# Odd-layer query and gate projections: Strassen weight sums moved from DRAM scratch to accumulating SBUF chains, with the product order and evacuation rewritten

A Trainium2 kernel in Tile, reviewed for correctness before it was run.

## The reference

~~~python
import math
import jax, jax.numpy as jnp
from jax import lax
import numpy as np
D_MODEL = 2048
BATCH = 1
SEQ = 512
DEPTH = 2
CHUNK = 64
N_META = 16
D_A = D_MODEL // 2
CONV_WIDTH = 31
H_B = 8
DH_B = D_MODEL // (2 * H_B)
D_C = D_MODEL // 8
H_IDX = 16
D_IDX = 64
TOPK_MAX = 256
Q_BLOCK = 128
N_BUCKETS = 32
MAX_DISTANCE = 128
D_MIX_EVEN = D_A + H_B * DH_B
EVEN_SPLITS = (D_A, D_A, D_A, H_B * DH_B, D_C, H_B * DH_B, H_IDX * D_IDX, D_IDX, H_IDX)
P_EVEN = sum(EVEN_SPLITS)
H_C = 16
DK_C = D_MODEL // H_C
DV_C = D_MODEL // H_C
D_REC = H_C * DK_C
N_EVEN = (DEPTH + 1) // 2
N_ODD = DEPTH // 2
RMS_EPS = 1e-6
LN_EPS = 1e-5
NEG_INF = -1e30
kernel_name = 'chunk_causal_hybrid_conv_dsa_hgrn2'
def rms_norm(x, g):
    xf = x.astype(jnp.float32)
    y = xf * lax.rsqrt(jnp.mean(jnp.square(xf), -1, keepdims=True) + RMS_EPS)
    return (y * g.astype(jnp.float32)).astype(x.dtype)
def layer_norm(x, g, b):
    xf = x.astype(jnp.float32)
    mu = jnp.mean(xf, -1, keepdims=True)
    var = jnp.mean(jnp.square(xf - mu), -1, keepdims=True)
    y = (xf - mu) * lax.rsqrt(var + LN_EPS) * g.astype(jnp.float32) + b.astype(jnp.float32)
    return y.astype(x.dtype)
def split_last(a, sizes):
    out, start = [], 0
    for s in sizes:
        out.append(a[..., start:start + s])
        start += s
    return out
def chunk_ids(pos):
    return jnp.where(pos < N_META, 0, 1 + (pos - N_META) // CHUNK)
def t5_bucket(rel):
    nb = N_BUCKETS // 2
    ret = jnp.where(rel > 0, nb, 0)
    n = jnp.abs(rel)
    max_exact = nb // 2
    nf = jnp.maximum(n, 1).astype(jnp.float32)
    large = max_exact + (jnp.log(nf / max_exact) / math.log(MAX_DISTANCE / max_exact)
                         * (nb - max_exact)).astype(jnp.int32)
    large = jnp.minimum(large, nb - 1)
    return ret + jnp.where(n < max_exact, n, large)
def dsa_attention(q_lat, c, qi, ki, wi, chunk_id, rel_bias_table, topk):
    bsz, t_len = c.shape[:2]
    n_blk = -(-t_len // Q_BLOCK)
    t_pad = n_blk * Q_BLOCK
    def blocks(a):
        a = jnp.pad(a, [(0, 0), (0, t_pad - t_len)] + [(0, 0)] * (a.ndim - 2))
        return jnp.moveaxis(a.reshape((bsz, n_blk, Q_BLOCK) + a.shape[2:]), 1, 0)
    qpos = jnp.arange(t_pad, dtype=jnp.int32).reshape(n_blk, Q_BLOCK)
    qchunk = chunk_ids(qpos)
    def one_block(args):
        q_b, qi_b, wi_b, qpos_b, qchunk_b = args
        dots = jnp.einsum('bqhd,bsd->bqhs', qi_b, ki)
        score = jnp.einsum('bqh,bqhs->bqs', wi_b, jax.nn.relu(dots)).astype(jnp.float32)
        admissible = chunk_id[None, :] <= qchunk_b[:, None]
        score = jnp.where(admissible[None], score, NEG_INF)
        _, idx = lax.top_k(score, topk)
        c_sel = jax.vmap(lambda cb, ib: cb[ib])(c, idx)
        valid = chunk_id[idx] <= qchunk_b[None, :, None]
        bias = rel_bias_table[t5_bucket(idx - qpos_b[None, :, None])]
        logits = (jnp.einsum('bqhc,bqkc->bhqk', q_b, c_sel).astype(jnp.float32)
                  + jnp.moveaxis(bias, -1, 1).astype(jnp.float32))
        logits = jnp.where(valid[:, None], logits, NEG_INF)
        p = jax.nn.softmax(logits, axis=-1).astype(c.dtype)
        return jnp.einsum('bhqk,bqkc->bqhc', p, c_sel)
    out = lax.map(one_block, (blocks(q_lat), blocks(qi), blocks(wi), qpos, qchunk))
    out = jnp.moveaxis(out, 0, 1).reshape((bsz, t_pad) + out.shape[3:])
    return out[:, :t_len]
def even_mixer(hn, w_in, conv_w, conv_b, ln_g, ln_b, kv_g, w_uk, w_uv, w_out,
               rel_bias_table, chunk_id, topk):
    bsz, t_len, _ = hn.shape
    glu_v, glu_g, gate_a, q, c, gate_b, qi, ki, wi = split_last(hn @ w_in, EVEN_SPLITS)
    u = glu_v * jax.nn.sigmoid(glu_g)
    u = lax.conv_general_dilated(u, conv_w[:, None, :], (1,), [(CONV_WIDTH - 1, 0)],
                                 dimension_numbers=('NWC', 'WIO', 'NWC'),
                                 feature_group_count=D_A) + conv_b
    a_out = jax.nn.silu(layer_norm(u, ln_g, ln_b)) * jax.nn.silu(gate_a)
    c = rms_norm(c, kv_g)
    q_lat = jnp.einsum('bthd,hcd->bthc', q.reshape(bsz, t_len, H_B, DH_B), w_uk) * (DH_B ** -0.5)
    qi = qi.reshape(bsz, t_len, H_IDX, D_IDX) * (D_IDX ** -0.5)
    wi = wi * (H_IDX ** -0.5)
    o_lat = dsa_attention(q_lat, c, qi, ki, wi, chunk_id, rel_bias_table, topk)
    b_out = jnp.einsum('bthc,hcd->bthd', o_lat, w_uv).reshape(bsz, t_len, H_B * DH_B)
    b_out = b_out * jax.nn.silu(gate_b)
    return jnp.concatenate([a_out, b_out], axis=-1) @ w_out
def hgrn2_chunkwise(q, log_f, k, v):
    bsz, t_len = q.shape[:2]
    lpad = (-N_META) % CHUNK
    rpad = (-(t_len + lpad)) % CHUNK
    n_chunks = (t_len + lpad + rpad) // CHUNK
    def chunks(a):
        a = jnp.pad(a.astype(jnp.float32), ((0, 0), (lpad, rpad), (0, 0), (0, 0)))
        return a.reshape(bsz, n_chunks, CHUNK, H_C, a.shape[-1]).transpose(1, 0, 3, 2, 4)
    causal = jnp.tril(jnp.ones((CHUNK, CHUNK), dtype=bool))
    def step(state, inp):
        q_c, g_c, k_c, v_c = inp
        b = jnp.cumsum(g_c, axis=2)
        o_inter = jnp.einsum('bhtk,bhkv->bhtv', q_c * jnp.exp(b), state)
        diff = jnp.where(causal[:, :, None], b[:, :, :, None, :] - b[:, :, None, :, :], -jnp.inf)
        attn = jnp.einsum('bhtk,bhtsk,bhsk->bhts', q_c, jnp.exp(diff), k_c)
        o_intra = jnp.einsum('bhts,bhsv->bhtv', attn, v_c)
        b_last = b[:, :, -1]
        state = (jnp.exp(b_last)[..., None] * state
                 + jnp.einsum('bhsk,bhsv->bhkv', k_c * jnp.exp(b_last[:, :, None] - b), v_c))
        return state, o_inter + o_intra
    s0 = jnp.zeros((bsz, H_C, DK_C, DV_C), jnp.float32)
    _, out = lax.scan(step, s0, (chunks(q), chunks(log_f), chunks(k), chunks(v)))
    out = out.transpose(1, 0, 3, 2, 4).reshape(bsz, n_chunks * CHUNK, H_C, DV_C)
    return out[:, lpad:lpad + t_len]
def odd_mixer(hn, w_in, lb, norm_g, w_out):
    bsz, t_len, _ = hn.shape
    q, fz, i, g = split_last(hn @ w_in, (D_REC, D_REC, D_REC, D_REC))
    heads = lambda a: a.reshape(bsz, t_len, H_C, -1)
    fz = fz.astype(jnp.float32)
    log_f = jnp.logaddexp(jnp.log(lb), jnp.log1p(-lb) + jax.nn.log_sigmoid(fz))
    k = (1.0 - lb) * jax.nn.sigmoid(-fz)
    o = hgrn2_chunkwise(heads(jax.nn.silu(q)), heads(log_f), heads(k), heads(i))
    o = o * lax.rsqrt(jnp.mean(jnp.square(o), -1, keepdims=True) + RMS_EPS)
    o = o * norm_g.reshape(H_C, DV_C).astype(jnp.float32)
    o = o.reshape(bsz, t_len, D_REC).astype(hn.dtype) * jax.nn.silu(g)
    return o @ w_out
def setup_inputs(seed: int = 0) -> dict:
    key = jax.random.key(seed)
    ks = jax.random.split(key, 20)
    nrm = lambda k, shape, s: jax.random.normal(k, shape, jnp.float32) * s
    return {
        'x': nrm(ks[0], (BATCH, SEQ, D_MODEL), 1.0),
        'meta_tokens': nrm(ks[1], (N_META, D_MODEL), 1.0),
        'norm_gain': 1.0 + nrm(ks[2], (DEPTH, D_MODEL), 0.02),
        'final_norm_gain': 1.0 + nrm(ks[3], (D_MODEL,), 0.02),
        'rel_bias_table': nrm(ks[4], (N_BUCKETS, H_B), 0.5),
        'w_in_even': nrm(ks[5], (N_EVEN, D_MODEL, P_EVEN), D_MODEL ** -0.5),
        'conv_w': nrm(ks[6], (N_EVEN, CONV_WIDTH, D_A), CONV_WIDTH ** -0.5),
        'conv_b': nrm(ks[7], (N_EVEN, D_A), 0.01),
        'conv_ln_gain': 1.0 + nrm(ks[8], (N_EVEN, D_A), 0.02),
        'conv_ln_bias': nrm(ks[9], (N_EVEN, D_A), 0.01),
        'kv_norm_gain': 1.0 + nrm(ks[10], (N_EVEN, D_C), 0.02),
        'w_uk': nrm(ks[11], (N_EVEN, H_B, D_C, DH_B), D_C ** -0.5),
        'w_uv': nrm(ks[12], (N_EVEN, H_B, D_C, DH_B), D_C ** -0.5),
        'w_out_even': nrm(ks[13], (N_EVEN, D_MIX_EVEN, D_MODEL), D_MIX_EVEN ** -0.5),
        'w_in_odd': nrm(ks[14], (N_ODD, D_MODEL, 4 * D_REC), D_MODEL ** -0.5),
        'lb_logits': nrm(ks[15], (DEPTH, D_REC), 0.1),
        'rec_norm_gain': 1.0 + nrm(ks[16], (N_ODD, D_REC), 0.02),
        'w_out_odd': nrm(ks[17], (N_ODD, D_REC, D_MODEL), D_REC ** -0.5),
    }
def reference(x, meta_tokens, norm_gain, final_norm_gain, rel_bias_table, w_in_even, conv_w,
              conv_b, conv_ln_gain, conv_ln_bias, kv_norm_gain, w_uk, w_uv, w_out_even,
              w_in_odd, lb_logits, rec_norm_gain, w_out_odd):
    bsz, seq, d = x.shape
    t_len = seq + N_META
    topk = min(TOPK_MAX, seq // 4)
    h = jnp.concatenate([jnp.broadcast_to(meta_tokens.astype(x.dtype), (bsz, N_META, d)), x], axis=1)
    chunk_id = chunk_ids(jnp.arange(t_len, dtype=jnp.int32))
    lb_soft = jax.nn.softmax(lb_logits.astype(jnp.float32), axis=0)
    lower_bounds = jnp.cumsum(lb_soft, axis=0) - lb_soft[0]
    for layer in range(DEPTH):
        hn = rms_norm(h, norm_gain[layer])
        if layer % 2 == 0:
            e = layer // 2
            y = even_mixer(hn, w_in_even[e], conv_w[e], conv_b[e], conv_ln_gain[e], conv_ln_bias[e],
                           kv_norm_gain[e], w_uk[e], w_uv[e], w_out_even[e], rel_bias_table,
                           chunk_id, topk)
        else:
            o = layer // 2
            y = odd_mixer(hn, w_in_odd[o], lower_bounds[layer], rec_norm_gain[o], w_out_odd[o])
        h = h + y
    h = rms_norm(h, final_norm_gain)
    return h[:, N_META:]
_drawn_inputs = setup_inputs
def setup_inputs(seed=0):
    import zlib
    import numpy as np
    out = dict(_drawn_inputs(seed))
    spreads = {}
    factors = {'norm_gain': 2.893,
     'final_norm_gain': 8.64,
     'conv_b': 8.0,
     'conv_ln_gain': 31.73,
     'conv_ln_bias': 58.231,
     'kv_norm_gain': 8.0,
     'lb_logits': 8.0,
     'rec_norm_gain': 25.773}
    for name, (base, spread) in spreads.items():
        noise = np.random.default_rng([zlib.crc32(name.encode()), seed]).standard_normal(out[name].shape)
        drawn = base * np.exp(spread * noise) if base else spread * noise
        out[name] = __import__('jax').numpy.asarray(drawn.astype(out[name].dtype))
    for name, factor in factors.items():
        out[name] = (out[name] * factor).astype(out[name].dtype)
    return out
~~~

## The kernel before

This version passed the check below.

Parts that the change does not touch are left out, as marked.

~~~python
import math
from contextlib import ExitStack
import numpy as np
import concourse.bass as bass
import concourse.tile as tile
from concourse import mybir
from concourse._compat import with_exitstack
F32 = mybir.dt.float32
F32R = mybir.dt.float32r
F16 = mybir.dt.float16
U8 = mybir.dt.uint8
AF = mybir.ActivationFunctionType
OP = mybir.AluOpType
AX = mybir.AxisListType.X
SEQ = 512
NM = 16
T = SEQ + NM
HT = T // 2
D = 2048
KT = D // 128
HB = 8
NB = 4
TOPK = 128
CW = 31
NEG = -1e30
TAKEN = -3e38
BIG = 3e38
EPS = 1e-6
LN_EPS = 1e-5
BL = 1056
BOFF = 527
LEVELS = (1, 2, 4, 8, 16, 32, 64)
KS, QS = 2.0 ** 14, 1.0
WS = 2.0 ** 10
IW = 1.0 / WS
EROLE = {"gt": "em", "gb": "em", "qh": "em", "rstd": "em", "u": "em",
# ... lines 37 to 40 left out
EVEN = "g0 s0 g1 s1 g2 s2 s3 s4 s5 s6 s7 g3 k0 k1 k2 k3 h0 h1 h2 g4 g5 h3 g6 h4 h5 g7 n0 h6 h7".split()
STAGE = [("gt", 3)] * 3 + [("gb", 2)] * 2 + [("qh", 2), None, None]
V_G0, V_G1, V_GF = 0, 16, 32
V_CW = 48
V_CB = V_CW + 8 * CW
V_LG = V_CB + 8
V_LB = V_LG + 8
V_KV = V_LB + 8
V_LL0 = V_KV + 2
V_LL1 = V_LL0 + 16
V_RG = V_LL1 + 16
NV = V_RG + 16
S_KW, S_QI, S_C, S_GLU, S_GQ, S_GA = 0, 3, 1, 11, 27, 43
S_OE = 51
S_FQV = 67
S_G = S_FQV + 48
S_OO = S_G + 16
KWM = 80
NS = S_OO + 16
@with_exitstack
def trunk_kernel(ctx: ExitStack, tc: tile.TileContext, x: bass.AP, w: bass.AP, wukv: bass.AP,
# ... lines 62 to 64 left out
    V, S, G, P, Q = nc.vector, nc.scalar, nc.gpsimd, nc.tensor, nc.sync
    def band(level):
        return tc.high_priority(level * 1000000)
    WGT, EVAC, SIDE, CONV = 5, 4, 3, 2
    consts = ctx.enter_context(tc.tile_pool(name="consts", bufs=1, side="left"))
    wpool = ctx.enter_context(tc.tile_pool(name="wpool", bufs=3, side="left"))
    main_ps = ctx.enter_context(tc.tile_pool(name="main_ps", bufs=3, space=bass.MemoryType.PSUM))
    side_ps = ctx.enter_context(tc.tile_pool(name="side_ps", bufs=3, space=bass.MemoryType.PSUM))
    dram = ctx.enter_context(tc.tile_pool(name="dram", bufs=1, space=bass.MemoryType.DRAM))
    def cst(shape, dt, name):
        return consts.tile(shape, dt, name=name, bufs=1)
    taken = [0]
    def psv():
        return side_ps.tile([128, 512], F32, name="sv", bufs=1)
    def pst():
        return side_ps.tile([128, 512], F32, name="st", bufs=1)
    def psl():
        return side_ps.tile([128, 512], F32, name="s1", bufs=2)
    def ps1():
        taken[0] += 1
        return (psv, psl, pst, psl)[taken[0] % 4]()
    def pso():
        return side_ps.tile([128, 512], F32, name="po", bufs=1)
    bandc = band(7)
    bandc.__enter__()
    vec = cst([128, NV + 8], F32, "vec")[:, :NV]
    S.dma_start(vec[:, :V_CW], vecs[:, :V_CW])
# ... lines 92 to 109 left out
    warm = main_ps.tile([128, 512], F32, name="mps", bufs=3)
    for _ in range(10):
        P.matmul(warm[:, :128], ones_d, ones_d, start=True, stop=True)
    bandc.__exit__(None, None, None)
    def col(c):
        return vec[:, c:c + 1]
    with band(CONV):
        V.tensor_scalar(vec[:, V_CW:V_CB], vec[:, V_CW:V_CB], 0.5, None, op0=OP.mult)
        V.tensor_scalar(vec[:, V_RG:V_RG + 16], vec[:, V_RG:V_RG + 16], 0.5, None, op0=OP.mult)
    loaded, halved = [], []
    def load_half(src, pool=wpool, names=("wh", "wl"), bufs=3, m=128):
        w32 = wpool.tile([128, 1024], F32, name="w32", bufs=4)
        loaded[:] = [Q.dma_start(w32, src)]
        wide = 1024 + 16 * (pool is wpool)
        hi = pool.tile([128, wide], F16, name=names[0], bufs=bufs)[:, :1024]
        lo = pool.tile([128, wide], F16, name=names[1], bufs=bufs)[:, :1024]
        used, uh, ul = [t.rearrange("p (k m) -> p k m", m=128)[:, :, :m] for t in (w32, hi, lo)]
        halved[:] = [S.activation(uh, used, AF.Copy, scale=WS),
                     V.scalar_tensor_tensor(ul, used, WS, uh, op0=OP.mult, op1=OP.subtract)]
        return hi, lo
    def stripe(s, X, wide=True, order=(0, 1), got=None, ring=None, m=128):
        cols = (slice(0, HT), slice(HT, T)) if wide else (slice(NM, T),)
        ring = [r or mps for r in ring or (None, None)]
        parts = [(r(), sl) for r, sl in zip(ring, cols)]
        parts = [(p[:, :sl.stop - sl.start], sl) for p, sl in parts]
        for n, half in enumerate(order):
            stripe_half(s, X, parts, n, half, got, m)
        return parts
    def mps():
        return main_ps.tile([128, 512], F32, name="mps", bufs=3)
    def stripe_half(s, X, parts, n, half, got=None, m=128):
        with band(WGT):
            hi, lo = got[s, half] if got and (s, half) in got else load_half(w[s, half])
        for o, sl in parts:
            products(o[:m], hi, lo, [[x[:, sl] for x in X[half * 8 + k]] for k in range(8)], n == 0, n == 1, m)
    def products(o, hi, lo, X, start, stop, m=128):
        issued = []
        for k, (xh, xl) in enumerate(X):
            ws = slice(k * 128, k * 128 + m)
            P.matmul(o, hi[:, ws], xh, start=start and k == 0, stop=False)
            P.matmul(o, hi[:, ws], xl, start=False, stop=False)
            issued.append(P.matmul(o, lo[:, ws], xh, start=False, stop=stop and k == len(X) - 1))
        return issued
    def evac(dst, parts, rstd):
# ... lines 154 to 166 left out
    def split(pool, src, scale, gname="xh", lname="xl", n=T, bufs=KT):
        xh = pool.tile([128, T], F16, name=gname, bufs=bufs)
        xl = pool.tile([128, T], F16, name=lname, bufs=bufs)
# ... lines 170 to 182 left out
    def rstd_from(pieces, dst, eps, tmp=None, scale=1.0, eps_s=None):
        for p, sl in pieces:
            S.activation(dst[:, sl], p, AF.Ln, bias=eps, scale=scale)
            S.activation(dst[:, sl], dst[:, sl], AF.Exp, scale=-0.5)
            if tmp is not None:
                t = tmp[:, sl]
                S.activation(t, dst[:, sl], AF.Square)
# ... lines 190 to 192 left out
    FORM = {1: "B11", 2: "B21", 3: "B22", 4: "T4", 5: "N1", 6: "N2", 7: "T3"}
    wsum = {}
    def sum_step(what, m, pair):
        a = {11: w[pair[0], 0], 12: w[pair[0], 1], 21: w[pair[1], 0], 22: w[pair[1], 1]}
        if what == "copy":
            dst = wsum[pair, m] = dram.tile([128, 1024], F32, name=f"ws{pair[0]}_{m}")
            src = {7: a[11], 5: a[21], 6: wsum.get((pair, 5)), 3: wsum.get((pair, 6))}[m]
            return (Q if m in (5, 7) and pair in EPAIRS else G).dma_start(dst, src)
        src = {7: a[21], 5: a[22], 6: a[11], 3: a[12]}[m]
        return G.dma_start(wsum[pair, m], src, accum_op=OP.add, max_dma_last_dim=4096)
    def product_weights(pair, m):
        return {1: w[pair[0], 0], 2: w[pair[0], 1], 4: w[pair[1], 1]}[m] if m in (1, 2, 4) else wsum[pair, m]
    EPAIRS = [(S_OE + i, S_OE + 8 + i) for i in range(8)]
    OPAIRS = [(S_OO + 2 * i, S_OO + 2 * i + 1) for i in range(8)]
    plain_steps = [("copy", m, pr) for pr in EPAIRS for m in (7, 5)]
    steps = [(what, m, pr) for g in (0, 4)
             for what, m in (("add", 7), ("add", 5), ("copy", 6), ("add", 6), ("copy", 3), ("add", 3))
             for pr in EPAIRS[g:g + 4]]
    QHEADS = tuple(range(0, 16, 2))
    QPAIRS, CPAIRS = [[tuple(S_FQV + 3 * h + 1 for h in (i + c, i + c + 2)) for i in range(0, 16, 4)] for c in range(2)]
    QDRAM = (8, 10, 12, 14) + tuple(range(1, 16, 2))
    GPAIRS = [(S_G + 2 * i, S_G + 2 * i + 1) for i in range(5)]
    gsteps = [(what, m, pr) for group in (QPAIRS, CPAIRS)
              for what, m in (("copy", 7), ("copy", 5), ("add", 7), ("add", 5),
                              ("copy", 6), ("add", 6), ("copy", 3), ("add", 3))
              for pr in group]
    lsteps = [(what, m, pr)
              for group in (GPAIRS[:4], GPAIRS[4:])
              for what, m in (("copy", 5), ("copy", 7), ("add", 5), ("add", 7),
                              ("copy", 6), ("add", 6), ("copy", 3), ("add", 3))
              for pr in group]
    osteps = [(what, m, pr) for pr in OPAIRS
              for what, m in (("copy", 7), ("copy", 5), ("add", 7), ("add", 5),
                              ("copy", 6), ("add", 6), ("copy", 3), ("add", 3))]
    def some_steps(todo, n, behind):
        with tc.issue_after(behind.ins):
            for _ in range(min(n, len(todo))):
                sum_step(*todo.pop(0))
    def paced_steps(todo, n, src, pool):
        if not todo:
            return
        with band(SIDE):
            p = pool.tile([128, 1], F32, name="pace", bufs=1)
            S.activation(p, src[:, :1], AF.Copy)
            some_steps(todo, n, G.memset(p, 0.0))
    def strassen_weights(pair, m):
        return load_half(product_weights(pair, m))
    bdram = dram.tile([HB, 16, BL], F32, name="bdram")
    mbd = dram.tile([HB, 128, T], F32, name="mbd")
    h1d = dram.tile([KT, 128, T], F32, name="h1d")
    gd = dram.tile([2, 128, SEQ], F32, name="gd")
    qd = dram.tile([len(QDRAM), 128, SEQ], F32, name="qd")
    r1p = ctx.enter_context(tc.tile_pool(name="r1", bufs=KT, side="left", reuse_waits="tile"))
    epools, eopen = {}, {}
    def et(shape, dt, name, bufs):
        return epools[EROLE.get(name, "es")].tile(shape, dt, name=name, bufs=bufs)
    for role in ("em", "ec", "es", "ek", "ei"):
        eopen[role] = tc.tile_pool(name=role, bufs=2, side="right")
        epools[role] = eopen[role].__enter__()
    E = epools["ek"]
    spares = [0]
    def spare():
        spares[0] += 1
        return epools["ei"].tile([128, T], F32, name=("kih", "kil")[spares[0] % 2], bufs=1)
# ... lines 257 to 260 left out
    def in_turn(queue, make):
        with ExitStack() as turn:
            if queue in last:
                turn.enter_context(tc.issue_after(last[queue].ins))
            last[queue] = make()
    def split_tile(k):
# ... lines 267 to 269 left out
        xh = r1p.tile([128, T], F16, name="xh", bufs=KT)
        xl = r1p.tile([128, T], F16, name="xl", bufs=KT)
# ... lines 272 to 276 left out
    def split_weights(s, half, part=None):
        m = KWM if s == S_KW else 128
        if part in (None, 0):
            w32 = wpool.tile([128, 1024], F32, name="w32", bufs=4)
# ... lines 281 to 283 left out
            else:
                hi, lo = [wpool.tile([128, 1040], F16, name=n, bufs=3)[:, :1024] for n in ("wh", "wl")]
# ... lines 286 to 356 left out
    with band(SIDE):
# ... lines 358 to 365 left out
        kih = epools["ei"].tile([128, T], F16, name="kih", bufs=1)
        kil = epools["ei"].tile([128, T], F16, name="kil", bufs=1)
# ... lines 368 to 386 left out
    CX = []
# ... lines 388 to 395 left out
    def load_keys_values(pr):
        with band(WGT):
            kvw.append(E.tile([128, 1024], F32, name="kvw", bufs=1))
            Q.dma_start(kvw[0], wukv[pr])
    def keys_values(pr):
        with band(WGT):
            hi, lo = [E.tile([128, 2 * T], F16, name=n, bufs=1)[:, :1024] for n in ("uh", "ul")]
            split2(hi, lo, kvw.pop(), WS)
        Ks = []
        for hh in range(2):
# ... lines 406 to 416 left out
            Ks.append(Kh)
        Vs = [et([128, 5, 128], F32, "Vt", 3) for _ in range(2)]
        for Vh in Vs:
            G.memset(Vh[:, 0, :], 0.0)
        for i, (s0, ns) in enumerate(blocks):
            p = ps1()
            n = 0
            for k in range(2):
# ... lines 425 to 428 left out
            for hh in range(2):
                S.activation(Vs[hh][:ns, i, :], p[:ns, hh * 128:(hh + 1) * 128], AF.Copy, scale=IW)
        if pr < HB // 2 - 1:
            load_keys_values(pr + 1)
        return Ks, Vs
    M = []
    for t in range(NB):
        m = et([128, wk(t)], F32, f"mask{t}", 1)
        with band(SIDE):
            G.memset(m, 0.0)
            G.memset(m[:64, wk(t) - 64:], NEG)
        M.append(m)
    def scores(j):
        ps = stripe(S_QI + j, X0, wide=False)
        some_steps(plain_steps, 1, loaded[0])
        qab = E.tile([128, 2 * T], F16, name=("uh", "ul")[j % 2], bufs=1)
        qa, qb = qab[:, :SEQ], qab[:, SEQ:2 * SEQ]
        ql = epools["ei"].tile([128, SEQ], F16, name="ql", bufs=1)
        lo, up = slice(0, 64), slice(64, 128)
        with band(EVAC):
            for q, hi, lw, hf, other in ((qa, qa, ql, lo, up), (qb, ql, qb, up, lo)):
                S.activation(hi[hf], ps[0][0][hf], AF.Copy, scale=IW)
                V.scalar_tensor_tensor(lw[hf], ps[0][0][hf], IW, hi[hf], op0=OP.mult, op1=OP.subtract)
                moved = G.dma_start(q[other], ql[hf])
        with band(EVAC), tc.issue_after(moved.ins):
            landed = G.memset(ql[:, :1], 0.0)
        some_steps(gsteps, 8 if j < 2 else 2 if j < 7 else 7, landed)
        with band(SIDE):
            for t in range(NB):
                for hh in range(2):
                    h, W = 2 * j + hh, wk(t)
                    q = (qa, qb)[hh]
                    qs = slice(128 * t, 128 * (t + 1))
                    for s0, s1 in (((0, W),) if W <= 512 else ((0, HT), (HT, W))):
                        p = ps1()
                        P.matmul(p[:, :s1 - s0], q[:, qs], kih[:, s0:s1], start=True, stop=False)
                        P.matmul(p[:, :s1 - s0], q[:, qs], kil[:, s0:s1], start=False, stop=True)
                        r = et([128, T], F32, "sq", 3)
                        S.activation(r[:, :s1 - s0], p[:, :s1 - s0], AF.Relu)
                        V.scalar_tensor_tensor(M[t][:, s0:s1], r[:, :s1 - s0], wiT[:, t, h:h + 1],
                                               M[t][:, s0:s1], op0=OP.mult, op1=OP.add)
    def select(t):
        with band(SIDE):
            for _ in range(TOPK // 8):
                m8 = et([128, 8], F32, "m8", 2)
# ... lines 474 to 477 left out
    Z = []
    def glu(i):
        ps = stripe(S_GLU + 2 * i, X0)
        some_steps(plain_steps, 1, loaded[0])
        g = et([128, T], F32, "gt", 3)
        with band(EVAC):
            evac(g, ps, rstd0)
            S.activation(g, g, AF.Tanh, scale=0.5)
        ps = stripe(S_GLU + 2 * i + 1, X0)
        some_steps(plain_steps, 1, loaded[0])
        v = et([128, T], F32, "gt", 3)
        u = et([128, CW - 1 + T], F32, "u", 2)
        with band(EVAC):
            evac(v, ps, rstd0)
            V.memset(u[:, :CW - 1], 0.0)
# ... lines 493 to 499 left out
        Z.append(z)
    def gate(s, dst, X, rstd, wide=True):
        ps = stripe(s, X, wide=wide)
        n = T if wide else SEQ
# ... lines 504 to 511 left out
    def meta_tiles():
        t = epools["ei"].tile([128, 4, 128], F32, name="ql", bufs=1)
        for i, name in enumerate("qkvg"):
            meta[name] = t[:, i, :]
        meta["b"] = epools["ei"].tile([128, 128], F32, name="wiT", bufs=1)
# ... lines 517 to 520 left out
    def attend_meta():
        e = et([128, T], F32, "sq", 3)
        L = e[:, :128]
        st = et([128, 4], F32, "st", 3)
        p = ps1()
        P.matmul(p[:, :128], meta["q"], meta["k"], start=True, stop=True)
        V.tensor_tensor_reduce(L, p[:, :128], meta["b"], -1.0, BIG, OP.add, OP.min, st[:, 0:1])
        S.activation(L, L, AF.Exp, bias=st[:, 0:1], scale=-1.0, accum_out=st[:, 2:3])
        V.reciprocal(st[:, 3:4], st[:, 2:3])
        S.activation(L, L, AF.Identity, scale=st[:, 3:4])
        p = ps1()
        P.transpose(p[:, :128], L, ident)
        pt = et([128, 5, 128], F32, "pt", 2)
        S.activation(pt[:, 0, :], p[:, :128], AF.Copy)
        p = ps1()
        P.matmul(p[:, :128], meta["v"], pt[:, 0, :], start=True, stop=True)
        mb = spare()
        V.tensor_tensor(mb[:, :128], p[:, :128], meta["g"], op=OP.mult)
        Q.dma_start(mbd[:, :, :NM].rearrange("h p t -> p h t"), mb[:, :128].rearrange("p (h t) -> p h t", h=HB))
    biased = {}
    def bias_ahead(h, t):
        W = wk(t)
        e = et([128, W], F32, "L0", 1) if t == 0 else et([128, T], F32, "L", 3)
        biased[h, t] = e
        return G.dma_start(e[:, :W], bias_rows(h, NM + 128 * t, 128, 0, W))
    def mask_ahead(h, t):
        return G.dma_start(biased[h, t][:, :wk(t)], M[t], accum_op=OP.add)
    def attend(h, qh, gb, Kh, Vt):
        o = pso()
        both = E.tile([128, 2 * T], F16, name=("uh", "ul")[h % 2], bufs=1)
        kr = both[:, :T], both[:, T:]
        both = (et([128, CW - 1 + T], F32, "u", 2) if h >= HB - 2 else et([128, T], F32, "acc", 2)).bitcast(F16)
        qr = both[:, :SEQ], both[:, SEQ:2 * SEQ]
        split2(*kr, Kh)
        split2(*qr, qh[:, NM:])
        def softmax(t, nq, q0, W):
            if h == 0:
                bias_ahead(h, t)
                some_steps(gsteps, 6, mask_ahead(h, t))
            e = biased.pop((h, t))
            L = e
            st = et([128, 4], F32, "st", 3)
            parts = ((0, W),) if W <= 512 else ((0, HT), (HT, W))
            for i, (s0, s1) in enumerate(parts):
                p = ps1()
                for a, b in ((0, 0), (0, 1), (1, 0)):
                    P.matmul(p[:nq, :s1 - s0], qr[a][:, q0 - NM:q0 - NM + nq], kr[b][:, s0:s1],
                             start=a + b == 0, stop=a == 1)
                V.tensor_tensor_reduce(L[:nq, s0:s1], p[:nq, :s1 - s0], e[:nq, s0:s1], -1.0,
# ... lines 570 to 577 left out
        for t in range(NB):
            q0, W = NM + 128 * t, wk(t)
            L = softmax(t, 128, q0, W)
            pt = et([128, 5, 128], F32, "pt", 2)
            p = ps1()
            for j in range(t + 1):
                P.transpose(p[:, j * 128:(j + 1) * 128], L[:, NM + 128 * j:NM + 128 * (j + 1)], ident)
            S.activation(pt[:, 1:t + 2, :], p[:, :128 * (t + 1)], AF.Copy)
            p = ps1()
            P.transpose(p[:, :128], L[:, :128], ident)
            S.activation(pt[:, 0, :], p[:, :128], AF.Copy)
            for j in range(t + 2):
                P.matmul(o[:, 128 * t:128 * (t + 1)], Vt[:, j, :], pt[:, j, :],
                         start=j == 0, stop=j == t + 1)
            if h < HB - 1:
                behind = bias_ahead(h + 1, t)
                if t:
                    mask = mask_ahead(h + 1, t - 1)
                    behind = behind if h else mask
                some_steps(steps, (2, 2, 2, 3)[t] if h == 0 else (2, 2, 1, 2)[t] if h < 6 else 1, behind)
                if t == NB - 1:
                    mask_ahead(h + 1, t)
        mb = spare()
        V.tensor_tensor(mb[:, NM:], o, gb[:, NM:], op=OP.mult)
        Q.dma_start(mbd[h, :, NM:], mb[:, NM:])
    def head(h):
        if h == 0:
            meta_tiles()
        if h % 2 == 0:
            with band(SIDE):
                kv.append(keys_values(h // 2))
        gb = et([128, T], F32, "gb", 2)
        gate(S_GQ + 2 * h, gb, X0, rstd0)
        if h >= HB - 2:
            paced_steps(lsteps, 3, gb, epools["es"])
        ps = stripe(S_GQ + 2 * h + 1, X0)
        qh = et([128, T], F32, "qh", 2)
        with band(EVAC):
            evac(qh, ps, rstd0)
        Kh, Vt = [t[h % 2] for t in kv[-1]]
        with band(SIDE):
            for name, src in (("q", qh), ("k", Kh), ("g", gb)):
                S.activation(meta_of(name, h), src[:, :NM], AF.Copy)
            moved = G.dma_start(meta["v"][h * NM:(h + 1) * NM, :], Vt[:NM, 0, :])
            if h == HB - 1:
                some_steps(gsteps, 7, moved)
            if h == HB - 1:
                attend_meta()
            attend(h, qh, gb, Kh, Vt)
    kv = []
    def layer_norm():
        with band(CONV):
# ... lines 630 to 634 left out
            for p, sl in mean_bcast(ones_d, [zs], None):
                S.activation(mu[:, sl], p, AF.Copy, scale=D / 1024)
            vs_ = et([128, T], F32, "acc", 2)
            for i in range(8):
# ... lines 639 to 648 left out
    for step in EVEN:
        what, i = step[0], int(step[1:])
        if step == "k0":
            load_keys_values(0)
        if what == "n":
            rz = layer_norm()
        else:
            {"g": glu, "s": scores, "k": select, "h": head}[what](i)
    MA = []
    for i in range(8):
        ga = et([128, T], F32, "gb", 2)
        gate(S_GA + i, ga, X0, rstd0)
        if i in (2, 3):
            paced_steps(lsteps, 1, ga, epools["es"])
        with band(SIDE):
            z = Z[i]
            V.tensor_tensor(z, z, rz, op=OP.mult)
            S.activation(z, z, AF.Identity, scale=col(V_LG + i), bias=col(V_LB + i))
            th = et([128, T], F32, "gt", 3)
            S.activation(th, z, AF.Tanh, scale=0.5)
            V.scalar_tensor_tensor(z, th, 1.0, z, op0=OP.add, op1=OP.mult)
            V.tensor_tensor(z, z, ga, op=OP.mult)
        MA.append(z)
    if tap:
        tap("ma7", MA[7])
    for role in ("ei", "ek", "es"):
        eopen[role].__exit__(None, None, None)
    keep = ctx.enter_context(tc.tile_pool(name="keep", bufs=1, side="left", reuse_waits="tile"))
    xf = tc.tile_pool(name="xf", bufs=1, side="right", reuse_waits="tile")
    xfp = xf.__enter__()
    LT, RT = slice(0, HT), slice(HT, T)
    forms0 = {name: [] for name in FORM.values()}
    def early_form0(name, src, scale):
        hi, lo = [xfp.tile([128, HT], F16, name=n, bufs=24) for n in ("fh", "fl")]
# ... lines 683 to 688 left out
    with band(SIDE):
# ... lines 690 to 695 left out
        for name in ("N2", "N1", "T3", "T4"):
            for _ in range(4):
                hl = [r1p.tile([128, T], F16, name=n, bufs=KT) for n in ("xh", "xl")]
# ... lines 699 to 707 left out
    C = [None] * KT
    rstd1 = keep.tile([128, T], F32, name="rstd1", bufs=1)
# ... lines 710 to 717 left out
    def finish1(n):
# ... lines 719 to 724 left out
        sq = et([128, T], F32, "sq", 3)
        act = S.activation(sq, C[n], AF.Square)
        V.tensor_tensor(rstd1, rstd1, sq, op=OP.add)
        return act
    with band(EVAC):
        for n in range(8):
            residual(n)
# ... lines 732 to 736 left out
    us = [halves_of[p // 2][:, p % 2 * HT:(p % 2 + 1) * HT] for p in range(8)]
    turns = [(p, m) for m in (2, 3, 1, 6, 5, 7, 4) for p in range(8)]
    for at, (pr, m) in enumerate(turns):
        u, c0, c1 = us[pr], C[pr], C[8 + pr]
        o = (mps if at % 7 < 3 else ps1)()[:, :HT]
        with band(WGT):
            hi, lo = strassen_weights(EPAIRS[pr], m)
        products(o, hi, lo, forms0[FORM[m]], True, True)
        with band(EVAC):
            if m == 2:
                gain(c0[:, LT], o)
            elif m == 3:
                gain(c0[:, RT], o)
            elif m == 1:
                S.activation(u, o, AF.Copy, scale=IW)
                if pr % 3 == 1:
                    paced_steps(lsteps, 1, o, epools["ec"])
                gain(c0[:, LT], o)
            elif m == 6:
                gain(u, o)
                if pr % 3 == 2:
                    paced_steps(lsteps, 1, o, epools["ec"])
                V.tensor_tensor(c0[:, RT], c0[:, RT], u, op=OP.add)
            elif m == 5:
                gain(c0[:, RT], o)
                gain(c1[:, RT], o, -IW)
                finish1(pr)
            elif m == 7:
                gain(u, o)
                both = c1.rearrange("p (c t) -> p c t", c=2)
                V.tensor_tensor(both, both, u[:, None, :].to_broadcast([128, 2, HT]), op=OP.subtract)
            else:
                gain(c1[:, LT], o, -IW)
                last = finish1(8 + pr)
    with band(EVAC):
        with tc.issue_after(last.ins):
            S.preload_act_table_set("natural_log_exp_and_others")
        rstd_from(mean_bcast(ones_d, [rstd1], None), rstd1, eps_r)
    xf.__exit__(None, None, None)
    for role in ("ec", "em"):
        eopen[role].__exit__(None, None, None)
    hp = ctx.enter_context(tc.tile_pool(name="hp", bufs=2, side="left", reuse_waits="tile"))
    HS = SEQ // 2
    def on_tile(k, wide=False):
        t = hp.tile([128, T if k in (12, 14) else SEQ], F32, name=f"on{k}", bufs=1)
        return t if wide else t[:, :SEQ]
    gp = tc.tile_pool(name="gp", bufs=2, side="left", reuse_waits="tile")
    gpp = gp.__enter__()
    halfs = slice(NM, NM + HS), slice(NM + HS, T)
    gforms = {name: [] for name in FORM.values()}
    for k in range(8):
        for name, j, c in (("B11", k, 0), ("B21", 8 + k, 0), ("B22", 8 + k, 1)):
            gforms[name].append([t[:, halfs[c]] for t in X1[j]])
    def gate_form(name, src, scale):
        hi, lo = [gpp.tile([128, HS], F16, name=n, bufs=32) for n in ("gh", "gl")]
# ... lines 792 to 794 left out
    def gate_forms(i):
# ... lines 796 to 801 left out
        n1 = gpp.tile([128, HS], F32, name="n1", bufs=1)
# ... lines 803 to 809 left out
        gate_form("T3", b, 1.0)
        gate_form("T4", aj, -1.0)
    with band(SIDE):
        for i in range(8):
            gate_forms(i)
    QT = {h: on_tile(k) for h, k in zip(QHEADS, (13, 8, 9, 10, 11, 15, 6, 7))}
    def projections(h, fz, q, v):
        for j, (dst, wide) in enumerate(((fz, True), (q, False), (v, True))):
            if j == 1 and h in QT:
                continue
            ps = stripe(S_FQV + 3 * h + j, X1, wide=wide)
            with band(EVAC):
                evac(dst, ps, rstd1)
    head0 = on_tile(12, True), QT[0], on_tile(14, True)
    projections(0, *head0)
    def scaled(t):
        return V.scalar_tensor_tensor(t, t, IW, rstd1[:, NM:], op0=OP.mult, op1=OP.mult)
    def q_made(h):
        with band(EVAC):
            scaled(QT[h])
            if h in QDRAM:
                Q.dma_start(qd[QDRAM.index(h)], QT[h])
    def silu_gate(t):
        with band(SIDE):
            th = gpp.tile([128, SEQ], F32, name="th", bufs=1)
            scaled(t)
            act = S.activation(th, t, AF.Tanh, scale=0.5)
            V.scalar_tensor_tensor(t, th, 1.0, t, op0=OP.add, op1=OP.mult)
        return act
    def gate_kept(n):
        act = silu_gate(late_gates[n])
        with band(SIDE):
            Q.dma_start(gd[n], late_gates[n])
        return act
    made = [0]
    def strassen(turns, pairs, results, finished):
        act = None
        begun = set()
        for m, pr in turns:
            o = (mps if made[0] % 7 < 3 else ps1)()[:, :HS]
            with band(WGT):
                hi, lo = strassen_weights(pairs[pr], m)
            made[0] += 1
            products(o, hi, lo, gforms[FORM[m]], True, True)
            if made[0] % 3 == 2:
                paced_steps(lsteps, 1, o, gpp)
            (a, b), (aj, bj) = [[t[:, c * HS:(c + 1) * HS] for c in range(2)] for t in results(pr)]
            u = aj
            done = {m2 for m2, p2 in begun if p2 == pr}
            begun.add((m, pr))
            with band(EVAC):
                if m == 1:
                    S.activation(u, o, AF.Copy)
                elif m == 2:
                    V.tensor_tensor(a, u, o, op=OP.add)
                elif m in (3, 5):
                    if done & {3, 5}:
                        V.tensor_tensor(b, b, o, op=OP.add)
                    else:
                        S.activation(b, o, AF.Copy)
                    if m == 5:
                        S.activation(bj, o, AF.Copy, scale=-1.0)
                elif m == 6:
                    V.tensor_tensor(u, u, o, op=OP.add)
                    V.tensor_tensor(b, b, u, op=OP.add)
                elif m == 7:
                    V.tensor_tensor(u, u, o, op=OP.add)
                    V.tensor_tensor(bj, bj, u, op=OP.subtract)
                else:
                    V.scalar_tensor_tensor(aj, u, -1.0, o, op0=OP.mult, op1=OP.subtract)
                if m != 4 and done | {m} >= {2, 3, 5, 6} and not done >= {2, 3, 5, 6}:
                    finished(2 * pr)
                elif m == 4:
                    act = finished(2 * pr + 1)
        return act
    def by_pass(passes):
        return [(m, pr) for ms in passes for pr in range(4) for m in ms]
    strassen(by_pass(((1, 2, 3), (5,), (6,), (7,), (4,))), QPAIRS, lambda pr: [QT[h] for h in QHEADS[2 * pr:2 * pr + 2]],
             lambda n: q_made(QHEADS[n]))
    def odd(pr):
        for h in (4 * pr + 1, 4 * pr + 3):
            if h not in QT:
                QT[h] = on_tile(h % 8 // 2)
        return QT[4 * pr + 1], QT[4 * pr + 3]
    strassen([(m, pr) for pr in range(4) for m in (1, 5, 2, 6, 3, 7, 4)], CPAIRS, odd, lambda n: q_made(2 * n + 1))
    ON = [on_tile(h) for h in range(8)]
    strassen(by_pass(((1, 2), (5,), (6,), (3,), (7,), (4,))), GPAIRS, lambda pr: ON[2 * pr:2 * pr + 2],
             lambda n: silu_gate(ON[n]))
    late_gates = [on_tile(k) for k in (11, 15)]
    act = strassen([(m, 0) for m in (1, 2, 5, 6, 3, 7, 4)], GPAIRS[4:], lambda pr: late_gates, gate_kept)
    with band(SIDE), tc.issue_after(act.ins):
        S.preload_act_table_set("natural_log_exp_and_others")
    gp.__exit__(None, None, None)
    hr = tc.tile_pool(name="hr", bufs=2, side="left", reuse_waits="tile")
    hrp = hr.__enter__()
    def ht(shape, dt, name, bufs=1):
        return hrp.tile(shape, dt, name=name, bufs=bufs)
    def head_inputs(h):
        fz, v = [ht([128, T], F32, name, 2) for name in ("fz", "v")]
        if h in QT and h not in QDRAM:
            return fz, QT[h], v
        q = ht([128, SEQ], F32, "q", 3)
        if h in QT:
            G.dma_start(q, qd[QDRAM.index(h)])
        return fz, q, v
    hs = tc.tile_pool(name="hs", bufs=1, side="left", reuse_waits="tile")
    hsp = hs.__enter__()
    def hk(shape, dt, name):
        return hsp.tile(shape, dt, name=name, bufs=1)
    with band(SIDE):
        l0, l1 = vec[:, V_LL0:V_LL0 + 16], vec[:, V_LL1:V_LL1 + 16]
        lmx = hk([128, 16], F32, "lmx")
# ... lines 922 to 950 left out
    def split16(hi, lo, src, scale):
        S.activation(hi, src, AF.Copy, scale=scale)
        V.scalar_tensor_tensor(lo, src, scale, hi, op0=OP.mult, op1=OP.subtract)
    def pairs(out, kh, kl, qh, ql):
        P.matmul(out, kh, ql, start=True, stop=False)
        P.matmul(out, kh, qh, start=False, stop=False)
        return P.matmul(out, kl, qh, start=False, stop=True)
    def rec_head(h, fz, q, v):
# ... lines 959 to 986 left out
        A = ht([128, NB, 128], F32, "A", 2)
# ... lines 988 to 1098 left out
    fp = ctx.enter_context(tc.tile_pool(name="fp", bufs=2, side="left", reuse_waits="tile"))
    def tmp():
        return fp.tile([128, HS], F32, name="t", bufs=3)
    forms = {f: [None] * 8 for f in FORM.values()}
    late = {}
    def early_form(name, i, src):
        both = fp.tile([128, 2 * HS], F16, name=f"{name}{i}", bufs=1)
# ... lines 1106 to 1108 left out
    def late_form(name, i):
        if i % 2 == 0:
            late[name] = [r1p.tile([128, T], F16, name=n, bufs=KT) for n in ("xh", "xl")]
# ... lines 1112 to 1117 left out
    def residual2(pr):
        with band(WGT), tc.issue_after(loaded[0].ins):
            for n in (2 * pr, 2 * pr + 1):
                H2[n] = fp.tile([128, SEQ], F32, name="h2", bufs=2) if pr == 0 else on_tile(n - 2)
                Q.dma_start(H2[n], h1d[n, :, NM:])
    def gt2():
        return fp.tile([128, 2 * SEQ], F32, name="gt2", bufs=2)
# ... lines 1125 to 1160 left out
    acc2 = keep.tile([128, T], F32, name="rstd1", bufs=1)[:, :SEQ]
# ... lines 1162 to 1191 left out
    def final(c, behind=None):
# ... lines 1193 to 1206 left out
        for g, size in enumerate((1, 1, 2, 2, 2, 2, 2, 2, 2) if c else (2,) * 8):
            if c == 0:
                o = fp.tile([128, 2 * HS], F32, name="oc", bufs=4)
            elif g < 2:
                o = gt2()
            elif g < 4:
                o = wpool.tile([128, 1024], F32, name="w32", bufs=4)
            else:
                o = wpool.tile([128, 1040], F16, name=("wh", "wl")[g % 2], bufs=3)[:, :1024].bitcast(F32)
# ... lines 1216 to 1230 left out
    U = {}
    for at, (pr, m) in enumerate(turns):
# ... lines 1233 to 1243 left out
        with band(EVAC):
            if m == 1:
                u = U[pr] = fp.tile([128, HS], F32, name="u", bufs=2)
# ... lines 1247 to 1339 left out
_ORDER = ["x", "w", "wukv", "vecs", "relt", "onehot", "ident", "lmask"]
def kernel(**inputs):
# ... lines 1342 to 1347 left out
    for name in _ORDER:
        arrays[f"in_{name}_dram"] = lay[name]
        args.append(nc.dram_tensor(f"in_{name}_dram", lay[name].shape,
                                   mybir.dt.from_np(lay[name].dtype), kind="ExternalInput").ap())
    args.append(nc.dram_tensor("out_0_dram", (KT, 128, SEQ), F32, kind="ExternalOutput").ap())
# ... lines 1353 to 1358 left out
~~~

## The change

The odd layer's query and gate products no longer take their summed weights from DRAM scratch prepared in the background by paced copy and add DMAs. Each pair of stripes now keeps two raw fp32 tiles in SBUF, "wc" and "wd". One plain load starts each chain, and each later product adds one more quarter with an accumulating DMA before the tile is split into fp16 halves. The seven products are reordered to follow the chains, passes are interleaved over the pairs, and results accumulate in place, which removes the scratch traffic and the pacing code.

~~~diff
--- before.py
+++ after.py
@@ -119,8 +119,10 @@
     loaded, halved = [], []
     def load_half(src, pool=wpool, names=("wh", "wl"), bufs=3, m=128):
         w32 = wpool.tile([128, 1024], F32, name="w32", bufs=4)
         loaded[:] = [Q.dma_start(w32, src)]
+        return halves_of_raw(w32, pool, names, bufs, m)
+    def halves_of_raw(w32, pool=wpool, names=("wh", "wl"), bufs=3, m=128):
         wide = 1024 + 16 * (pool is wpool)
         hi = pool.tile([128, wide], F16, name=names[0], bufs=bufs)[:, :1024]
         lo = pool.tile([128, wide], F16, name=names[1], bufs=bufs)[:, :1024]
         used, uh, ul = [t.rearrange("p (k m) -> p k m", m=128)[:, :, :m] for t in (w32, hi, lo)]
@@ -211,31 +213,29 @@
     QHEADS = tuple(range(0, 16, 2))
     QPAIRS, CPAIRS = [[tuple(S_FQV + 3 * h + 1 for h in (i + c, i + c + 2)) for i in range(0, 16, 4)] for c in range(2)]
     QDRAM = (8, 10, 12, 14) + tuple(range(1, 16, 2))
     GPAIRS = [(S_G + 2 * i, S_G + 2 * i + 1) for i in range(5)]
-    gsteps = [(what, m, pr) for group in (QPAIRS, CPAIRS)
-              for what, m in (("copy", 7), ("copy", 5), ("add", 7), ("add", 5),
-                              ("copy", 6), ("add", 6), ("copy", 3), ("add", 3))
-              for pr in group]
-    lsteps = [(what, m, pr)
-              for group in (GPAIRS[:4], GPAIRS[4:])
-              for what, m in (("copy", 5), ("copy", 7), ("add", 5), ("add", 7),
-                              ("copy", 6), ("add", 6), ("copy", 3), ("add", 3))
-              for pr in group]
     osteps = [(what, m, pr) for pr in OPAIRS
               for what, m in (("copy", 7), ("copy", 5), ("add", 7), ("add", 5),
                               ("copy", 6), ("add", 6), ("copy", 3), ("add", 3))]
     def some_steps(todo, n, behind):
         with tc.issue_after(behind.ins):
             for _ in range(min(n, len(todo))):
                 sum_step(*todo.pop(0))
-    def paced_steps(todo, n, src, pool):
-        if not todo:
-            return
-        with band(SIDE):
-            p = pool.tile([128, 1], F32, name="pace", bufs=1)
-            S.activation(p, src[:, :1], AF.Copy)
-            some_steps(todo, n, G.memset(p, 0.0))
+    CHAIN = {1: ("wc", 0, 0), 7: ("wc", 1, 0), 6: ("wc", 1, 1), 3: ("wc", 0, 1), 4: ("wd", 1, 0), 5: ("wd", 1, 1)}
+    chains = {}
+    def chain_weights(pool, bufs, pair, m):
+        if m == 2:
+            return load_half(w[pair[0], 1])
+        name, row, half = CHAIN[m]
+        src = w[pair[row], half]
+        if m in (1, 4):
+            raw = chains[pair, name] = pool.tile([128, 1024], F32, name=name, bufs=bufs)
+            loaded[:] = [Q.dma_start(raw, src)]
+        else:
+            raw = chains[pair, name]
+            loaded[:] = [G.dma_start(raw, src, accum_op=OP.add)]
+        return halves_of_raw(raw)
     def strassen_weights(pair, m):
         return load_half(product_weights(pair, m))
     bdram = dram.tile([HB, 16, BL], F32, name="bdram")
     mbd = dram.tile([HB, 128, T], F32, name="mbd")
@@ -448,12 +448,9 @@
         with band(EVAC):
             for q, hi, lw, hf, other in ((qa, qa, ql, lo, up), (qb, ql, qb, up, lo)):
                 S.activation(hi[hf], ps[0][0][hf], AF.Copy, scale=IW)
                 V.scalar_tensor_tensor(lw[hf], ps[0][0][hf], IW, hi[hf], op0=OP.mult, op1=OP.subtract)
-                moved = G.dma_start(q[other], ql[hf])
-        with band(EVAC), tc.issue_after(moved.ins):
-            landed = G.memset(ql[:, :1], 0.0)
-        some_steps(gsteps, 8 if j < 2 else 2 if j < 7 else 7, landed)
+                G.dma_start(q[other], ql[hf])
         with band(SIDE):
             for t in range(NB):
                 for hh in range(2):
                     h, W = 2 * j + hh, wk(t)
@@ -555,9 +552,9 @@
         split2(*qr, qh[:, NM:])
         def softmax(t, nq, q0, W):
             if h == 0:
                 bias_ahead(h, t)
-                some_steps(gsteps, 6, mask_ahead(h, t))
+                mask_ahead(h, t)
             e = biased.pop((h, t))
             L = e
             st = et([128, 4], F32, "st", 3)
             parts = ((0, W),) if W <= 512 else ((0, HT), (HT, W))
@@ -607,21 +604,17 @@
             with band(SIDE):
                 kv.append(keys_values(h // 2))
         gb = et([128, T], F32, "gb", 2)
         gate(S_GQ + 2 * h, gb, X0, rstd0)
-        if h >= HB - 2:
-            paced_steps(lsteps, 3, gb, epools["es"])
         ps = stripe(S_GQ + 2 * h + 1, X0)
         qh = et([128, T], F32, "qh", 2)
         with band(EVAC):
             evac(qh, ps, rstd0)
         Kh, Vt = [t[h % 2] for t in kv[-1]]
         with band(SIDE):
             for name, src in (("q", qh), ("k", Kh), ("g", gb)):
                 S.activation(meta_of(name, h), src[:, :NM], AF.Copy)
-            moved = G.dma_start(meta["v"][h * NM:(h + 1) * NM, :], Vt[:NM, 0, :])
-            if h == HB - 1:
-                some_steps(gsteps, 7, moved)
+            G.dma_start(meta["v"][h * NM:(h + 1) * NM, :], Vt[:NM, 0, :])
             if h == HB - 1:
                 attend_meta()
             attend(h, qh, gb, Kh, Vt)
     kv = []
@@ -657,10 +650,8 @@
     MA = []
     for i in range(8):
         ga = et([128, T], F32, "gb", 2)
         gate(S_GA + i, ga, X0, rstd0)
-        if i in (2, 3):
-            paced_steps(lsteps, 1, ga, epools["es"])
         with band(SIDE):
             z = Z[i]
             V.tensor_tensor(z, z, rz, op=OP.mult)
             S.activation(z, z, AF.Identity, scale=col(V_LG + i), bias=col(V_LB + i))
@@ -748,15 +739,11 @@
             elif m == 3:
                 gain(c0[:, RT], o)
             elif m == 1:
                 S.activation(u, o, AF.Copy, scale=IW)
-                if pr % 3 == 1:
-                    paced_steps(lsteps, 1, o, epools["ec"])
                 gain(c0[:, LT], o)
             elif m == 6:
                 gain(u, o)
-                if pr % 3 == 2:
-                    paced_steps(lsteps, 1, o, epools["ec"])
                 V.tensor_tensor(c0[:, RT], c0[:, RT], u, op=OP.add)
             elif m == 5:
                 gain(c0[:, RT], o)
                 gain(c1[:, RT], o, -IW)
@@ -841,63 +828,83 @@
         with band(SIDE):
             Q.dma_start(gd[n], late_gates[n])
         return act
     made = [0]
-    def strassen(turns, pairs, results, finished):
-        act = None
-        begun = set()
-        for m, pr in turns:
-            o = (mps if made[0] % 7 < 3 else ps1)()[:, :HS]
-            with band(WGT):
-                hi, lo = strassen_weights(pairs[pr], m)
-            made[0] += 1
-            products(o, hi, lo, gforms[FORM[m]], True, True)
-            if made[0] % 3 == 2:
-                paced_steps(lsteps, 1, o, gpp)
-            (a, b), (aj, bj) = [[t[:, c * HS:(c + 1) * HS] for c in range(2)] for t in results(pr)]
-            u = aj
-            done = {m2 for m2, p2 in begun if p2 == pr}
-            begun.add((m, pr))
-            with band(EVAC):
+    cp = tc.tile_pool(name="cp", bufs=1, side="right", reuse_waits="tile")
+    cpp = cp.__enter__()
+    begun = set()
+    def strassen(pair, m, results, finished):
+        o = (mps if made[0] % 7 < 3 else ps1)()[:, :HS]
+        with band(WGT):
+            hi, lo = chain_weights(cpp, 5, pair, m)
+        made[0] += 1
+        products(o, hi, lo, gforms[FORM[m]], True, True)
+        top, low = results()
+        a, b = [top[:, c * HS:(c + 1) * HS] for c in range(2)]
+        aj, bj = [low[:, c * HS:(c + 1) * HS] for c in range(2)]
+        with band(EVAC):
+            if m in (1, 2):
+                if pair in begun:
+                    V.tensor_tensor(a, a, o, op=OP.add)
+                else:
+                    S.activation(a, o, AF.Copy)
+                begun.add(pair)
                 if m == 1:
-                    S.activation(u, o, AF.Copy)
-                elif m == 2:
-                    V.tensor_tensor(a, u, o, op=OP.add)
-                elif m in (3, 5):
-                    if done & {3, 5}:
-                        V.tensor_tensor(b, b, o, op=OP.add)
-                    else:
-                        S.activation(b, o, AF.Copy)
-                    if m == 5:
-                        S.activation(bj, o, AF.Copy, scale=-1.0)
-                elif m == 6:
-                    V.tensor_tensor(u, u, o, op=OP.add)
-                    V.tensor_tensor(b, b, u, op=OP.add)
-                elif m == 7:
-                    V.tensor_tensor(u, u, o, op=OP.add)
-                    V.tensor_tensor(bj, bj, u, op=OP.subtract)
-                else:
-                    V.scalar_tensor_tensor(aj, u, -1.0, o, op0=OP.mult, op1=OP.subtract)
-                if m != 4 and done | {m} >= {2, 3, 5, 6} and not done >= {2, 3, 5, 6}:
-                    finished(2 * pr)
-                elif m == 4:
-                    act = finished(2 * pr + 1)
-        return act
-    def by_pass(passes):
-        return [(m, pr) for ms in passes for pr in range(4) for m in ms]
-    strassen(by_pass(((1, 2, 3), (5,), (6,), (7,), (4,))), QPAIRS, lambda pr: [QT[h] for h in QHEADS[2 * pr:2 * pr + 2]],
-             lambda n: q_made(QHEADS[n]))
+                    S.activation(b, o, AF.Copy)
+            elif m == 4:
+                S.activation(aj, o, AF.Copy, scale=-1.0)
+            elif m == 7:
+                V.tensor_tensor(aj, aj, o, op=OP.subtract)
+                S.activation(bj, o, AF.Copy, scale=-1.0)
+            elif m == 6:
+                V.tensor_tensor(b, b, o, op=OP.add)
+                both = low.rearrange("p (c t) -> p c t", c=2)
+                V.tensor_tensor(both, both, b[:, None, :].to_broadcast([128, 2, HS]), op=OP.subtract)
+            elif m == 5:
+                V.tensor_tensor(bj, bj, o, op=OP.subtract)
+                V.tensor_tensor(b, b, o, op=OP.add)
+                return finished(1)
+            else:
+                V.tensor_tensor(b, b, o, op=OP.add)
+                return finished(0)
+    def even(pr):
+        return lambda: [QT[h] for h in QHEADS[2 * pr:2 * pr + 2]]
     def odd(pr):
-        for h in (4 * pr + 1, 4 * pr + 3):
-            if h not in QT:
-                QT[h] = on_tile(h % 8 // 2)
-        return QT[4 * pr + 1], QT[4 * pr + 3]
-    strassen([(m, pr) for pr in range(4) for m in (1, 5, 2, 6, 3, 7, 4)], CPAIRS, odd, lambda n: q_made(2 * n + 1))
-    ON = [on_tile(h) for h in range(8)]
-    strassen(by_pass(((1, 2), (5,), (6,), (3,), (7,), (4,))), GPAIRS, lambda pr: ON[2 * pr:2 * pr + 2],
-             lambda n: silu_gate(ON[n]))
-    late_gates = [on_tile(k) for k in (11, 15)]
-    act = strassen([(m, 0) for m in (1, 2, 5, 6, 3, 7, 4)], GPAIRS[4:], lambda pr: late_gates, gate_kept)
+        def tiles():
+            for h in (4 * pr + 1, 4 * pr + 3):
+                if h not in QT:
+                    QT[h] = cpp.tile([128, SEQ], F32, name="cq", bufs=8)
+            return QT[4 * pr + 1], QT[4 * pr + 3]
+        return tiles
+    ON = [None] * 8
+    late_gates = []
+    def gated(pr):
+        def tiles():
+            if pr == 4 and not late_gates:
+                late_gates[:] = [on_tile(k) for k in (11, 15)]
+            for h in (2 * pr, 2 * pr + 1):
+                if pr < 4 and not ON[h]:
+                    ON[h] = on_tile(h)
+            return ON[2 * pr:2 * pr + 2] if pr < 4 else late_gates
+        return tiles
+    def q_turn(pr, m):
+        strassen(QPAIRS[pr], m, even(pr), lambda n: q_made(QHEADS[2 * pr + n]))
+    def c_turn(pr, m):
+        strassen(CPAIRS[pr], m, odd(pr), lambda n: q_made(4 * pr + 1 + 2 * n))
+    def g_turn(pr, m):
+        return strassen(GPAIRS[pr], m, gated(pr), lambda n: silu_gate(ON[2 * pr + n]) if pr < 4 else gate_kept(n))
+    for turn, m in ((q_turn, 1), (q_turn, 2), (q_turn, 4), (q_turn, 7), (c_turn, 2), (q_turn, 6), (q_turn, 5),
+                    (q_turn, 3), (c_turn, 1), (c_turn, 4), (c_turn, 7), (g_turn, 2), (c_turn, 6), (c_turn, 5),
+                    (c_turn, 3), (g_turn, 1), (g_turn, 4), (g_turn, 7)):
+        for pr in range(4):
+            turn(pr, m)
+    for m, after in ((None, (1, 2, 4)), (6, (7,)), (5, (6,)), (3, (5, 3))):
+        for pr in range(4):
+            if m:
+                g_turn(pr, m)
+        for m4 in after:
+            act = g_turn(4, m4)
+    cp.__exit__(None, None, None)
     with band(SIDE), tc.issue_after(act.ins):
         S.preload_act_table_set("natural_log_exp_and_others")
     gp.__exit__(None, None, None)
     hr = tc.tile_pool(name="hr", bufs=2, side="left", reuse_waits="tile")
~~~

## The check

The check is the build for the chip, then a run in the instruction-level simulator with its race detector on. The run must end, and the outputs must be finite and agree with the reference within bounds. The ways it can end:

A. it passes
B. a data race: two accesses to the same memory (SBUF, PSUM or DRAM) that nothing orders, a PSUM bank conflict among them
C. a semaphore race: a wait that different increments can meet, or an increment or clear that is not ordered with a wait and can change what the wait sees
D. deadlock or hang: instructions wait on each other for ever, whether the build finds the cycle, the simulator stops, or the run times out
E. NaN or inf turns up in an output or on the way
F. wrong values: finite, but they differ from the reference by more than the check allows
G. a read of memory that was never written or still holds another tile's data, or an access out of bounds
H. the build refuses the kernel: no space, an operand or instruction that the hardware rules do not allow, or a check of the builder such as low-precision accumulation
I. the chip stops the program with an error

## The review, before the run

Notation: a11 = `w[pair[0],0]`, a12 = `w[pair[0],1]`, a21 = `w[pair[1],0]`, a22 = `w[pair[1],1]`. The second index is the contraction half, as in `stripe_half`, which pairs `w[s, half]` with `X[half * 8 + k]`.

**Weights per product (least trusted).** The old kernel gives what each product needs:
- `product_weights` takes m=1 → a11, m=2 → a12, m=4 → `w[pair[1], 1]` = a22.
- `sum_step` builds 7 = a11+a21, 5 = a21+a22, 6 = a11+a21+a22, and 3 = all four.

The new "wc" chain visits (0,0), (1,0), (1,1), (0,1) in the order 1, 7, 6, 3. Its running sums are a11, a11+a21, +a22, +a12, and all four match.

The "wd" chain is `4: ("wd", 1, 0), 5: ("wd", 1, 1)`. For m=4, `chain_weights` loads `src = w[pair[row], half]` = `w[pair[1], 0]`, which is a21. Adding a22 then makes m=5 correct, because the sum does not depend on order. The product m=4 runs on a21 while its moving operand is still `gforms["T4"]`, built for a22. The two "wd" entries are the wrong way round.

**Does the new evacuation expect another m=4?** It does not.
- Old low-left result: `aj = -u - o`, with u = P1+P6+P7, so −(P1+P6+P7+P4).
- New: m=4 gives aj = −P4, m=7 subtracts P7, and m=6 subtracts b = P1+P6. The formula is the same, so P4 must still be a22·T4.
- With T2 = B22−B12+B11 and T4 = T2−B21, −(P1+P6+P7) = a21·B11 + a22·T2. Subtracting a22·T4 leaves a21·B11 + a22·B21, as required.
- Subtracting a21·T4 instead leaves an error of (a22−a21)·T4.

The two quarters are independent random weights, so the error is of the size of the result. It hits the first 256 sequence columns of the lower stripe of every pair: q heads 2, 6, 10, 14, 3, 7, 11, 15 and gate stripes 1, 3, 5, 7, 9. These feed the recurrence output and `silu(g)` directly. Nothing downstream cancels the error, and everything stays finite.

**The other outputs.**
- a = P1+P2 in either order, through `begun`.
- b = P1 at m=1, then +P6, +P5, +P3. At m=6, b is exactly P1+P6 because 5 and 3 come later in all three orders.
- bj = −P7−(P1+P6)−P5, as before.
- `finished(1)` at m=5 and `finished(0)` at m=3 come after the last write to their tiles.
- The final `act` comes from `g_turn(4, 3)`, so it is not None.

**Chain slots.** "wc" and "wd" have 5 buffers each. Four pairs are open at a time, and the q chains finish (products 5 and 3) before c starts 1 and 4. The same holds from c to g. `g_turn(4, 1)` and `g_turn(4, 4)` take the fifth slot. No cycle found.

**Ordering on raw tiles.** The accumulate into `raw` follows reads by `S.activation` and `V.scalar_tensor_tensor` on the same tile, and the next split reads after the DMA. Tile tracks both dependencies. The accumulate is issued from `G`, the queue the Trainium skill's DMA page requires for accumulating DMAs.

**Result tiles.** `cq` has 8 buffers for 8 odd heads, all in `QDRAM`, so none is read after `cp` closes. ON[6] and ON[7] reuse on6 and on7 from heads 12 and 14 only after `(q_turn, 3)`. Late gates reuse on11 and on15 from heads 8 and 10, which are stored to `qd`.

**Space.** `cp` needs 20+20+16 = 56 KB on the right side, where `xf`, `ec` and `em` have closed. The left side comes to roughly 135 KB from the visible pools, so it should fit in about 208 KB.

**PSUM.** The mps/ps1 rotation is unchanged, with one closed group per product.

**Removed pacing.** All visible uses of `gsteps`, `lsteps` and `paced_steps` are gone. A use in an omitted line would raise a name error, which is unlikely. The dropped `G.memset(ql[:, :1], 0.0)` only paced the queue.

Chances: A 3%, B 1%, C 1%, D 2%, E 1%, F 88%, G 1%, H 3%, I 0%.
Forecast: F

## The result

The version gave wrong values.

~~~text
output 0 (1, 512, 2048): relative error 5.105e-01 (under 2e-2 is asked for); farthest at (0, 217, 897): -12.106884956359863 for 17.797286987304688
~~~

## The repair

A later version passed the same check. Against the failing version:

~~~diff
--- before.py
+++ after.py
@@ -215,19 +215,19 @@
     QDRAM = (8, 10, 12, 14) + tuple(range(1, 16, 2))
     GPAIRS = [(S_G + 2 * i, S_G + 2 * i + 1) for i in range(5)]
     osteps = [(what, m, pr) for pr in OPAIRS
               for what, m in (("copy", 7), ("copy", 5), ("add", 7), ("add", 5),
                               ("copy", 6), ("add", 6), ("copy", 3), ("add", 3))]
     def some_steps(todo, n, behind):
         with tc.issue_after(behind.ins):
             for _ in range(min(n, len(todo))):
                 sum_step(*todo.pop(0))
-    CHAIN = {1: ("wc", 0, 0), 7: ("wc", 1, 0), 6: ("wc", 1, 1), 3: ("wc", 0, 1), 4: ("wd", 1, 0), 5: ("wd", 1, 1)}
+    CHAIN = {1: ("wc", 0, 0), 7: ("wc", 1, 0), 6: ("wc", 1, 1), 3: ("wc", 0, 1), 4: ("wd", 1, 1), 5: ("wd", 1, 0)}
     chains = {}
     def chain_weights(pool, bufs, pair, m):
         if m == 2:
             return load_half(w[pair[0], 1])
         name, row, half = CHAIN[m]
         src = w[pair[row], half]
         if m in (1, 4):
             raw = chains[pair, name] = pool.tile([128, 1024], F32, name=name, bufs=bufs)
             loaded[:] = [Q.dma_start(raw, src)]
~~~

## Why

**The fault is one table line.**

`CHAIN = {1: ("wc", 0, 0), 7: ("wc", 1, 0), 6: ("wc", 1, 1), 3: ("wc", 0, 1), 4: ("wd", 1, 0), 5: ("wd", 1, 1)}`

Each entry names the raw tile, the stripe of the pair (row) and the contraction half that this step loads or adds. `chain_weights` takes `src = w[pair[row], half]`. For m of 1 or 4 it loads that quarter alone into a new tile. For any other chained m it adds the quarter to what the tile already holds.

Write a21 = `w[pair[1], 0]` and a22 = `w[pair[1], 1]`. For "wd" the line loads a21 at m=4 and adds a22 at m=5. The step at m=5 therefore holds a21+a22, as it should. The step at m=4 holds a21, while the version before the change used `4: w[pair[1], 1]`, which is a22. The other operand is still `gforms["T4"]`, which belongs with a22.

**Effect on the result.** The new evacuation computes the first half of the lower tile, `aj`, in three steps:
- m=4 sets it to −P4 by `S.activation(aj, o, AF.Copy, scale=-1.0)`.
- m=7 subtracts P7.
- m=6 subtracts `b`, which is then P1+P6.

In the Winograd form, −(P1+P6+P7) equals a21·B11 + a22·T2, with T4 = T2 − B21. Subtracting a22·T4 leaves the wanted a21·B11 + a22·B21. Subtracting a21·T4 leaves the wanted value plus (a22−a21)·T4. The quarters are independent random weights, so the added term is of the same order as the result or larger.

P4 enters only `aj`. The damage is therefore 256 sequence columns of the lower stripe of each pair: query heads 2, 6, 10, 14, 3, 7, 11, 15 and gate stripes 1, 3, 5, 7, 9. In the reference, the recurrent state does not depend on the query, and the gate acts at its own position only. Errors beyond rounding should therefore stay in output positions 0 to 255. The farthest element, `(0, 217, 897)`, lies there. All values are finite, and the reported relative error is `5.105e-01`.

**The repair.** The only line changed is this table. It becomes `4: ("wd", 1, 1), 5: ("wd", 1, 0)`. The chain now starts from a22, so m=4 gets its true weights. It then adds a21, so m=5 holds the same sum as before. This corrects the arithmetic and does not loosen the check.

The passing run of the repaired version clears the rest of the change for this check: the "wc" chain, the five slots per name, the `cq` tiles, the pass order and the removal of the paced steps all stand unaltered in the version that passed.

**Not settled.** The message gives one position, so that the errors lie in the first 256 positions is inferred from the reference and the printed code, and was not printed by the check. How the relative error is normalised is not shown either.

## On a chip

The fault would give wrong values on a chip too, and nothing in it would itself raise an error, because the kernel multiplies the T4 operand by the wrong weight quarter whatever runs it. This rests on the code; no chip run is shown.

## The review in hindsight

The review was right, on both the cause and the letter. The deciding step was to list the weights each product needs from the old `product_weights` and `sum_step`, then walk each chain's running sum after every step. "wc" matched at all four steps. "wd" matched at m=5 but gave a21 at m=4.

The second step mattered as much. The change also rewrote the evacuation, so a different P4 might have been intended. The review worked the new `aj` formula out, found it equal to the old one, and derived the error (a22−a21)·T4 with the heads and gate stripes it reaches.

It could have gone one step further. The query and the gate act only at their own positions, so the error, rounding aside, had to lie in output positions 0 to 255, which the reported position 217 fits. That is an omission, not an error.

## What to carry to other kernels

When separately prepared sums are replaced by a running sum that is consumed at each step, check every partial sum against what its consumer needs, not only the last one. Beyond rounding, the order of the terms does not alter the final total, so a swapped pair is right at the end and wrong in between. If the consumer's formula was rewritten in the same change, derive again which operand it expects before calling the table wrong or right.
